# A change to a kernel

A Trainium2 kernel in raw Bass. Each change is traced through the code before it is run; then its result is given, and at the end why.

## The inputs

From the reference program:

~~~python
D_MODEL = 1024
BATCH = 1
SEQ = 256
DEPTH = 1
D_MIX = D_MODEL
RWKV_WIDTH = D_MIX // 2
RWKV_HEAD_DIM = 64
RWKV_HEADS = RWKV_WIDTH // RWKV_HEAD_DIM
DECAY_LORA = 64
ICLR_LORA = 64
GATE_LORA = 128
GLA_V_WIDTH = D_MIX - RWKV_WIDTH
GLA_HEADS = 4
GLA_DV = GLA_V_WIDTH // GLA_HEADS
GLA_DK = GLA_DV // 2
GLA_K_WIDTH = GLA_HEADS * GLA_DK
GLA_GATE_LORA = 16
GLA_TAU = 16.0
GLA_CHUNK = 16
N_GROUPS = 4
EXPERTS_PER_GROUP = 8
N_EXPERTS = N_GROUPS * EXPERTS_PER_GROUP
TOP_K = 2
D_EXPERT = 512
MOE_BLOCK = 128
RMS_EPS = 1e-6
RWKV_GN_EPS = 64e-5
RWKV_SPLITS = (RWKV_WIDTH, RWKV_WIDTH, RWKV_WIDTH, DECAY_LORA, DECAY_LORA, ICLR_LORA, ICLR_LORA, GATE_LORA)
GLA_SPLITS = (GLA_K_WIDTH, GLA_K_WIDTH, GLA_V_WIDTH, GLA_GATE_LORA, GLA_GATE_LORA, GLA_V_WIDTH)
RWKV_COLS = sum(RWKV_SPLITS)
D_IN_PROJ = RWKV_COLS + sum(GLA_SPLITS)
DEPTH_2 = 2
N_EVEN = (DEPTH_2 + 1) // 2
N_ODD = DEPTH_2 // 2
Q_BLOCK = 128
EPS = 1e-6
SB_HEADS = 8
SB_HEAD_DIM = 64
MLA_HEADS = 8
def setup_inputs(seed=0):
    out = dict(first_inputs(seed))
    for name, value in second_inputs(seed + 1).items():
        if name != "x":
            out[name + "_2"] = value
    return out
def setup_inputs(seed=0):
    import zlib
    import numpy as np
    out = dict(_drawn_inputs(seed))
    spreads = {}
    factors = {'rw_ln_b': 4.122,
     'moe_b_coarse': 3.5,
     'moe_b_fine': 3.016,
     'att_q_latent_norm_2': 5.425,
     'att_kv_latent_norm_2': 3.754,
     'att_q_norm_2': 3.385,
     'att_k_norm_2': 4.162,
     'ssm_norm_2': 42.958,
     'ssm_a_re_2': 200.0,
     'dffn_norm_2': 5.68,
     'moe_norm_2': 4.348,
     'ssm_a_im_2': 2.9,
     'ssm_log_dt_2': 2.913,
     'ssm_b_re_2': 2.863,
     'ssm_b_im_2': 3.255,
     'ssm_c_re_2': 2.995,
     'ssm_c_im_2': 2.827}
    for name, (base, spread) in spreads.items():
        noise = np.random.default_rng([zlib.crc32(name.encode()), seed]).standard_normal(out[name].shape)
        drawn = base * np.exp(spread * noise) if base else spread * noise
        out[name] = jnp.asarray(drawn.astype(out[name].dtype))
    for name, factor in factors.items():
        out[name] = (out[name] * factor).astype(out[name].dtype)
    return out
~~~

## The kernel

This version passes the check below. Parts that the changes do not touch are left out, as marked.

~~~python
from contextlib import ExitStack
import numpy as np
import concourse.bass as bass
from concourse import mybir
F32 = mybir.dt.float32
ALU = mybir.AluOpType
ACT = mybir.ActivationFunctionType
AXX = mybir.AxisListType.X
P = 128
T = 256
TT = T // P
D = 1024
# ... lines 13 to 39 left out
CAP = P
HALF = CAP // 2
QUART = CAP // 4
THIRDS = 3 * QUART
ROOM = (CAP, THIRDS, THIRDS, HALF, HALF, HALF, QUART, HALF)
WIDE = sum(w > HALF for w in ROOM)
# ... lines 46 to 51 stand in the diff
def load_place(n, j):
    return PLACES[n % len(PLACES)][j]
def load_count(n, j):
    return n // len(PLACES) + 1
# ... lines 56 to 69 left out
def constants():
# ... lines 71 to 76 left out
    k = {"ident": eye}
# ... lines 78 to 113 left out
class Ring:
    def __init__(self, banks, filled, emptied, stages):
        self.banks, self.filled, self.emptied = banks, filled, emptied
        self.at, n = {}, 0
# ... lines 118 to 121 left out
    def bank(self, n):
        return self.banks[n % len(self.banks)]
    def claim(self, pe, n):
        if n >= len(self.banks):
            pe.wait_ge(self.emptied, n - len(self.banks) + 1)
        return self.bank(n)
    def claim_two(self, pe, n, after=-1):
        pe.wait_ge(self.emptied, max(n - len(self.banks) + 2, after + 1))
        return self.bank(n), self.bank(n + 1)
    def take(self, eng, n):
        eng.wait_ge(self.filled, n + 1)
        return self.bank(n)
    def landed(self, eng, n):
        eng.wait_ge(self.emptied, n + 1)
class Own:
    def __init__(self, eng, sem):
        self.eng, self.sem, self.n = eng, sem, 0
# ... lines 139 to 145 left out
def block_kernel(nc, a, out):
    ctx = ExitStack()
    with ctx:
        def sb(name, shape, dt=F32, stack=None):
            return (stack or ctx).enter_context(nc.sbuf_tensor(name, shape, dt))
        def sem(name):
            return ctx.enter_context(nc.semaphore(name))
# ... lines 153 to 158 left out
        x_sb = sb("x_sb", [P, TT, D])
# ... lines 160 to 179 left out
        ident = cst("ident")
        low = ctx.enter_context(nc.psum_tensor("low", [P, 4, 512], F32))
        high = ctx.enter_context(nc.psum_tensor("high", [P, 4, 512], F32))
        psum = [low[:, i, :] for i in range(4)] + [high[:, i, :] for i in range(4)]
# ... lines 184 to 215 left out
        S = sb("S", [P, NCH, 4, HD], stack=rw)
# ... lines 217 to 225 left out
        both = xn[:, 0, 0:2 * T].rearrange("p (a b) -> p a b", a=2)
# ... lines 227 to 304 left out
        group = range(WIDE, LAST)
        xg4 = hT[:, :, :].rearrange("p a b -> p (a b)").rearrange("p (l q c) -> p l q c", l=N_E2 - 1 - WIDE, q=KT)
# ... lines 307 to 331 left out
        sel4 = yq[:, :].rearrange("p (l t c) -> p l t c", l=N_E2 - 1 - WIDE, t=TT)
        hTl = sb("hTl", [P, 4, QUART], stack=ffn)
        rank_o = sb("rank_o", [P, TT, N_E2], stack=ffn)
        wexp_o = sb("wexp_o", [P, TT, N_E2], stack=ffn)
# ... lines 336 to 340 left out
        selTh = hact[:, 0, 3, :]
        yacch = sg[:, :, :].rearrange("p a b -> p (a b)")
# ... lines 343 to 421 left out
        s5_arg = sem("s5_arg")
        s5_val = sem("s5_val")
        s5_mat = sem("s5_mat")
# ... lines 425 to 431 stand in the diff
            for kind, count in (("w", 2), ("x", 2)) if l < NLEV else (("w", 2), ("xt", 1)):
                for t in range(TT):
                    inv_at[kind, l, t] = inv_len
# ... lines 435 to 466 left out
        wout = Ring([S_.bank(S_.at["rw1_tam"] + i) for i in (2, 0, 3, 1)], wout_filled, wout_emptied, [("out", 4)])
# ... lines 468 to 540 left out
        class Mixed:
            def __init__(self):
                self.filled, self.emptied = sem("mixed_filled"), sem("mixed_emptied")
                self.gate_filled, self.silu = sem("mixed_gate_filled"), sem("mixed_silu")
                self.sel_ready, self.up_copied = sem("mixed_sel_ready"), sem("mixed_up_copied")
# ... lines 546 to 551 stand in the diff
                self.seq = [(wide if n in WIDE_AT else half).pop(0) for n in range(UNITS)]
                self.at = {u: n for n, u in enumerate(self.seq)}
                self.chosen = sorted([k for k in range(N_E2) if k not in group[1:]], key=self.first)
                stages = []
                for k in self.gathers(-1):
                    stages.append((("x", k), self.banks_of(k)))
                for n in range(UNITS + 1):
                    if n:
                        stages.append((("hT", n - 1), 1))
                    if n < UNITS:
                        stages.append((("hid", n), 1))
                    stages += [(("z", k), 4) for k in self.scatters(n)]
# ... lines 564 to 566 left out
                stages += [(("z", k), 4) for k in self.scatters(UNITS + 1)]
                self.ring = Ring(psum[0:4], self.filled, self.emptied, stages)
            def wide(self, k):
                return k < WIDE
# ... lines 571 to 574 left out
            def ends(self, n):
                return n >= 0 and self.seq[n][1] == NFC - 1
# ... lines 577 to 582 left out
            def scatters(self, n):
                return [k for k in range(N_E2) if self.at[k, NFC - 1] + 2 == n]
            def lane(self, k):
                return k if self.wide(k) else (k - WIDE + 1) % (N_E2 - WIDE)
            def choice(self, k):
                if k in group:
                    return sel4[:, k - group[0]]
# ... lines 590 to 594 left out
            def gates_before(self, n):
                return sum(self.wide(k) for k, _ in self.seq[:n])
            def wide_before(self, n):
                return max(i for i in range(n) if self.wide(self.seq[i][0]))
# ... lines 599 to 666 left out
        def _(sp):
# ... lines 668 to 674 left out
            sp.dma_start(x_sb[:, 0, :], a["x"][0, 0:P, :]).then_inc(x_in, 16)
            sp.dma_start(ident, a["con"][:, 0:P]).then_inc(first_in, 16)
            sp.dma_start(par[:], a["par"]).then_inc(first_in, 16)
            sp.dma_start(x_sb[:, 1, :], a["x"][0, P:T, :]).then_inc(x_second, 16)
# ... lines 679 to 775 left out
            def fixed(n, j):
                s = load_place(n, j)
                sp.dma_start(flat_slot(s), (g2_, u2_, d2_)[j][FIXED * NFC + mix2.seq[n][1]]).then_inc(slot_in[s], 16)
# ... lines 779 to 804 left out
            def chunk(n, j):
                k, c = mix2.seq[n]
# ... lines 807 to 816 left out
            for n in range(3, UNITS + 1):
                if n < UNITS:
# ... lines 819 to 821 left out
                    chunk(n, 1)
                if n > 3:
                    sp.wait_ge(down_read, N_E1 + NFC + n - 3)
                    chunk(n - 1, 2)
# ... lines 826 to 832 stand in the diff
        def _(pe):
            def mm(o, l, r, start=True, stop=True):
                return nc.tensor.matmul(o, l, r, start=start, stop=stop)
            def keep_busy(b, n):
                for _ in range(n):
                    mm(b[:, 0:T], ident, con[:, C0["before"][0]:C0["before"][0] + T])
            def turn(name, t):
                pe.wait_ge(normed, TT * NORMS.index(name) + t + 1)
                for j in range(2):
                    b = V.claim(pe, tile_item(name, t, j))
                    for q in range(4):
                        c = (4 * j + q) * P
                        last = nc.tensor.transpose(b[:, q * P:q * P + P], xn[:, t, c:c + P], ident)
# ... lines 846 to 848 left out
            def turn_piece(name, t, j):
                b = V.claim(pe, piece_item(name, t, j))
                for q in range(4):
                    c = (4 * j + q) * P
                    last = nc.tensor.transpose(b[:, q * P:q * P + P], x_sb[:, t, c:c + P], ident)
# ... lines 854 to 917 left out
            for d in range(DIRS):
                pe.wait_ge(gl_ops, d + 1)
                b = S_.claim(pe, S_.at[f"gl{d}_kt"])
                for t in range(TT):
                    for k in range(2):
                        last = nc.tensor.transpose(b[:, t * T + k * P:t * T + k * P + P],
                                                   gKh[:, d, k, t * P:t * P + P], ident)
                last.then_inc(S_.filled, 1)
                two = [V.claim(pe, V.at[f"gl{d}_q"] + e) for e in range(2)]
                for t in range(TT):
                    for k in range(2):
                        q, tk = (2 * t + k) * P, slice(t * P, t * P + P)
# ... lines 930 to 1007 left out
            half = [slice(64 * c, 64 * c + 64) for c in range(2)]
            def operands(d, t):
                b = S_.claim(pe, S_.at[f"rw{d}_tr"] + 3 * t)
                for r in range(2):
                    for k in range(4):
                        for e in half:
                            j = (4 * r + k) * 64
                            last = mm(b[e, j:j + 64], ARd[d][e, k, t, 0, half[r]], ident[e, e])
                last.then_inc(S_.filled, 1)
                for i in range(2):
                    b = S_.claim(pe, S_.at[f"rw{d}_tr"] + 3 * t + 1 + i)
                    for k in range(4):
                        last = nc.tensor.transpose(b[:, k * P:k * P + P], BKhd[d][:, i, k, t * P:t * P + P], ident)
                    last.then_inc(S_.filled, 1)
            def products(d, n, t, i, ks=range(4), ring=V):
                two = ring.claim_two(pe, n)
                for q, k in enumerate(ks):
                    for e in range(2):
                        for c in range(2):
                            tk = slice(t * P + 64 * c, t * P + 64 * c + 64)
# ... lines 1028 to 1031 left out
            def local(d, t):
                n = V.at[f"rw{d}_l"] + 4 * t
                two = V.claim_two(pe, n)
                for k in range(4):
                    for e in range(2):
                        for c in range(2):
                            tk = slice(t * P + 64 * c, t * P + 64 * c + 64)
# ... lines 1039 to 1043 left out
            def values():
                pe.wait_ge(shifted, 7)
                for t in range(TT):
                    b = S_.claim(pe, S_.at["vt"] + t)
                    for k in range(4):
                        last = nc.tensor.transpose(b[:, k * P:k * P + P], pT[:, 8 + k, t * P:t * P + P], ident)
                    last.then_inc(S_.filled, 1)
            def solved(d, fill):
# ... lines 1052 to 1070 left out
                def turned_X(l, t):
                    b = S_.claim(pe, turned_item(d, l, t))
                    for k in range(4):
                        last = nc.tensor.transpose(b[:, k * P:k * P + P],
                                                   X[:, t, 2 * k:2 * k + 2, :].rearrange("p a b -> p (a b)"), ident)
# ... lines 1076 to 1308 left out
            def dense(x):
# ... lines 1310 to 1322 left out
                if x is moe2:
# ... lines 1324 to 1330 left out
                    for s in range(UNITS // six * six, UNITS):
# ... lines 1332 to 1345 left out
            def gathered(x):
                def hidden(bank, b, half, parity, arrived_, at=None):
                    j = (3 * parity if at is None else at) + half
                    pe.wait_ge(slot_in[j], 16 * arrived_)
                    for q in range(KT):
                        last = mm(psum[bank % 4][:, :], xgT[:, b, q, :], k_block(j, q), q == 0, q == KT - 1)
                    last.then_inc(x.x_filled, 1)
                def gather(n, b, bank):
                    for j in range(2):
                        if n is not None:
                            pe.wait_ge(x.x_emptied, n + j - 3)
                        o = psum[(bank + j) % 4]
# ... lines 1358 to 1363 left out
                def turn_hidden(n, bank, up_item):
                    pe.wait_ge(x.x_emptied, up_item + 1)
                    o = psum[bank % 4]
                    for f in range(4):
                        last = nc.tensor.transpose(o[:, f * CAP:f * CAP + CAP], hsb[:, f * P:f * P + P], ident)
# ... lines 1369 to 1394 left out
                def one(i, k, base, first, last):
# ... lines 1396 to 1399 left out
                    for c in range(x.nfc):
# ... lines 1401 to 1432 left out
                        if c == min(1, x.nfc - 1):
# ... lines 1434 to 1437 left out
                            for t in range(TT):
                                r = nc.tensor.transpose(o[:, t * P:t * P + P], sel[:, b, t, :], ident)
# ... lines 1440 to 1445 left out
                up_item = n - len(x.items(False, True)) + x.items(False, True).index(f"up{x.nfc - 1}")
# ... lines 1447 to 1453 left out
            def mixed_hidden(n, part):
                m, ring = mix2, mix2.ring
                k, c = m.seq[n]
# ... lines 1457 to 1461 left out
                if m.wide(k) and part == 0 and m.gates_before(n):
                    before = m.wide_before(n)
                    pe.wait_ge(m.silu, before + 1)
                    if ROOM[m.seq[before][0]] == THIRDS:
                        ring.landed(pe, ring.at["hid", before])
                if ROOM[k] == CAP:
# ... lines 1468 to 1473 left out
                if ROOM[k] == THIRDS and part == 0:
                    gate, up = mixed_weights(n, 0), mixed_weights(n, 1)
                    for q in range(KT):
                        for i in range(4):
                            c_ = slice(QUART * min(i, 2), QUART * min(i, 2) + QUART)
# ... lines 1479 to 1482 left out
                if ROOM[k] == THIRDS:
# ... lines 1484 to 1494 left out
                else:
                    o = ring.bank(ring.at["hid", n])
                if ROOM[k] == QUART:
# ... lines 1498 to 1511 left out
            def packed(x):
                m, ring, weights, hidden = mix2, mix2.ring, mixed_weights, mixed_hidden
                def turn_hidden(n):
                    ring.landed(pe, ring.at["hid", n])
                    o = ring.claim(pe, ring.at["hT", n])
                    w = ROOM[m.seq[n][0]]
                    for f in range(4):
                        last = nc.tensor.transpose(o[:, f * w:f * w + w], hsb[0:w, f * P:f * P + P], ident[0:w, 0:w])
                    last.then_inc(ring.filled, 1)
                def down_proj(n):
                    k, c = m.seq[n]
                    w = weights(n, 2)[:].rearrange("p a b -> p (a b)").rearrange("p (t n) -> p t n", t=4)
                    ring.landed(pe, ring.at["hT", n])
                    lane = m.lane(k)
                    if m.wide(k) and c == 0 and lane:
                        pe.wait_ge(m.y_emptied, 2 * lane)
                    if ROOM[k] == CAP:
# ... lines 1529 to 1534 left out
                    elif ROOM[k] == THIRDS:
                        for f in range(4):
                            for i in range(4):
                                c_ = slice(QUART * min(i, 2), QUART * min(i, 2) + QUART)
# ... lines 1539 to 1549 left out
                    else:
                        if c == 0 and lane:
                            pe.wait_ge(m.yh_emptied, lane)
                        for f in range(2 if ROOM[k] == QUART else 0):
# ... lines 1554 to 1558 left out
                        for f in range(0 if ROOM[k] == QUART else 4):
# ... lines 1560 to 1563 left out
                        if c == NFC - 1:
                            last.then_inc(m.yh_filled, 1)
                    if c < NFC - 1:
                        last.then_inc(down_read, 1)
                def scatter(k):
                    if m.wide(k):
                        pe.wait_ge(m.y_emptied, 2 * m.lane(k) + 2)
# ... lines 1571 to 1599 stand in the diff
                        scatter(k)
                    for k in m.gathers(n):
                        gather_mixed(k)
                    for j in m.parts(n):
# ... lines 1604 to 1609 stand in the diff
                m, ring = quads1, quads1.ring
                def weights(e, j):
                    pe.wait_ge(slot_in[weight_slot(e, j)], weight_load(e, j))
                    return weight_slot(e, j)
                def hidden(e):
                    g, c = e // 4, slice(QUART * (e % 4), QUART * (e % 4) + QUART)
# ... lines 1616 to 1625 left out
                def turn_hidden(e, n):
                    pe.wait_ge(m.hid_ready, n)
                    o = ring.claim(pe, ring.at["hT", e])
                    for f in range(4):
                        last = nc.tensor.transpose(o[:, f * QUART:f * QUART + QUART], hq[:, f * P:f * P + P],
                                                   ident[0:QUART, 0:QUART])
# ... lines 1632 to 1650 left out
                def turn_choice(g):
                    pe.wait_ge(m.sel_weighted, g + 1)
                    o = ring.claim(pe, ring.at["selT", g])
                    for t in range(TT):
                        last = nc.tensor.transpose(o[:, t * P:t * P + P], sel[:, g % 2, t, :], ident)
# ... lines 1656 to 1680 left out
                keep_busy(ring.claim(pe, ring.at["z", m.groups - 1]), 4)
                scatter(m.groups - 1)
                keep_busy(V.claim(pe, tile_item("att", 0)), 4)
# ... lines 1684 to 1693 left out
            def gather_mixed(k):
                m, ring = mix2, mix2.ring
                pe.wait_ge(m.sel_ready, m.chosen.index(k) + 1)
                src, width = m.choice(k), ROOM[k]
# ... lines 1698 to 1707 left out
            def gather_part(j):
                m, ring = mix2, mix2.ring
                n = HALF * len(group)
                pe.wait_ge(m.sel_ready, m.chosen.index(group[0]) + 1)
                o = ring.claim(pe, ring.at["xg", j])
                for q in range(2):
                    c = (2 * j + q) * P
                    for t in range(TT):
                        last = mm(o[:, q * n:q * n + n], xn[:, t, c:c + P], sel4[:, :, t, 0:HALF], t == 0, t == 1)
                last.then_inc(ring.filled, 1)
            def experts(x, rank_item, count_item, *sparse):
# ... lines 1719 to 1726 left out
                keep_busy(psum[7], 2 if x is moe1 else 1)
# ... lines 1728 to 1734 left out
                keep_busy(psum[7], 2 if x is moe1 else 3)
                V.landed(pe, count_item if x is moe1 else tile_item("route2", 1))
                pe.wait_ge(normed, TT * NORMS.index("ln2" if x is moe1 else "moe") + TT)
# ... lines 1738 to 1748 left out
            keep_busy(psum[5], 2)
# ... lines 1750 to 1752 left out
            keep_busy(V.claim(pe, tile_item("att", 0)), 5)
            for t in range(TT):
                turn("att", t)
                if t == 0:
                    keep_busy(S_.claim(pe, S_.at["lat"]), 4)
# ... lines 1758 to 1766 left out
            for j in range(2):
                b = V.claim(pe, V.at["lat"] + j)
                for k in range(2 - j):
                    for t in range(TT):
                        c = (2 * j + k) * P
                        last = nc.tensor.transpose(b[:, k * T + t * P:k * T + t * P + P], lat[:, t, c:c + P], ident)
# ... lines 1773 to 1815 left out
            def turn_pair(hp):
                pe.wait_ge(p_ready, hp + 1)
                for k in range(2):
                    b = S_.claim(pe, S_.at[f"turned{hp}"] + k)
                    for i in range(3):
                        last = nc.tensor.transpose(b[:, i * P:i * P + P], mp[hp % 2][:, k, i * P:i * P + P], ident)
# ... lines 1822 to 2022 left out
        def _(act):
            own = Own(act, act_own)
            def f(o, i, func, bias=0.0, scale=1.0, **k):
                return nc.scalar.activation(o, i, func, bias=bias, scale=scale, **k)
            def root(name, o, i):
                act.wait_ge(meansq, ROOTS.index(name) + 1)
# ... lines 2029 to 2064 left out
            for d in range(DIRS):
                b = S_.take(act, S_.at[f"gl{d}_kt"])
                f(gKt[:, d].rearrange("p a b -> p (a b)"), b[:, :], ACT.Copy).then_inc(S_.emptied, 1)
# ... lines 2068 to 2165 left out
            for t in range(TT):
                b = V.take(act, V.at["mixT"] + t)
                f(hT[:, 0:4, t * P:t * P + P], b[:, :].rearrange("p (k c) -> p k c", k=4), ACT.Copy
                  ).then_inc(V.emptied, 1)
            def gates(phase, n, credit, filled, emptied, done, blocks=range(4)):
                for h in blocks:
                    act.wait_ge(filled, n + h + 1)
                    act.wait_ge(emptied, n + h - 1 + credit)
                    b = V.bank(phase + h)
# ... lines 2175 to 2189 left out
            def square_piece(t, c):
                cols = slice(c * 512, c * 512 + 512)
                f(xn[:, t, cols], x_sb[:, t, cols], ACT.Square, accum_out=st[:, 2 * t + c:2 * t + c + 1]
                  ).then_inc(piece_squared, 1)
            def scale_tile(name, t):
                act.wait_ge(scaled_by, (0 if name == "ln2" else 2) + t + 1)
                f(xn[:, t, :], x_sb[:, t, :], ACT.Copy, scale=st[:, 84 + t:85 + t]).then_inc(normed, 1)
# ... lines 2197 to 2207 left out
            def quads(x):
                m, ring = quads1, quads1.ring
                def hid(e, n, before):
                    b = ring.take(act, ring.at["hid", e])
                    act.sem_inc(gate_read, 1)
                    act.sem_inc(gu_read, 1)
                    if before is not None:
                        ring.landed(act, ring.at["hid", before])
                    f(part[:, 0, :], b[2 * QUART:CAP, :], ACT.Copy).then_inc(m.hid_copied, 1)
                    act.wait_ge(m.gate_sum, n)
                    f(sgx[0:QUART, :], gq[:, :], ACT.Silu).then_inc(m.silu, 1)
                for e, before in zip(Y_ORDER, (None, *Y_ORDER)):
# ... lines 2220 to 2227 left out
                    act.sem_inc(down_read, 1)
                    if before is not None:
                        ring.landed(act, ring.at["y", before])
                    f(part[:, 1, :], b[2 * QUART:CAP, :], ACT.Copy).then_inc(m.y_copied, 1)
# ... lines 2232 to 2235 left out
            for t in range(TT):
                unread = xgT[:, t, :, :].rearrange("p a b -> p (a b)")
                for c in range(2):
                    cols = slice(c * 512, c * 512 + 512)
                    act.wait_ge(half_scaled, 2 * t + c + 1)
                    f(unread[:, cols], x_sb[:, t, cols], ACT.Square, accum_out=st[:, 2 * t + c:2 * t + c + 1])
# ... lines 2242 to 2252 left out
            def stick_copied(hp):
                for k in range(2):
                    b = sticks.take(act, sticks.at[f"z{hp}"] + k)
                    f(sz[hp][:, k, :], b[:, 0:3 * P], ACT.Copy).then_inc(sticks.emptied, 1)
# ... lines 2257 to 2267 left out
            def probabilities(hp):
                act.wait_ge(maxed, hp + 1)
                for k in range(2):
                    for q, c in enumerate((slice(0, P), slice(P, 3 * P))):
# ... lines 2272 to 2324 left out
            for u in range(NFC):
                gates(V.at["ffn"], V.at["ffn"] + 4 * u, 0, V.filled, V.emptied, silu_done, range(1))
                if 0 < u < NFC:
# ... lines 2328 to 2330 left out
                    f(shared_sum[:, :], b[:, :], ACT.Copy).then_inc(first_copied, 1)
# ... lines 2332 to 2346 left out
            for jj in range(4):
                b = V.take(act, V.at["u"] + jj)
                f(uT[:, jj, :, :], in_steps(b[:, 0:T]), ACT.Copy).then_inc(V.emptied, 1)
# ... lines 2350 to 2373 left out
            def packed(x):
                m, ring = mix2, mix2.ring
                for n, (k, c) in enumerate(m.seq):
                    rows_ = slice(0, ROOM[k])
# ... lines 2378 to 2382 left out
                    act.sem_inc(gate_read, 1)
                    if n:
                        ring.landed(act, ring.at["hid", n - 1])
                    if ROOM[k] == QUART:
                        f(part[:, 0, :], src[HALF:CAP, :], ACT.Copy).then_inc(m.quart_copied, 1)
                        act.wait_ge(m.quart_sum, c + 1)
                        f(sgx[QUART:HALF, :], part[0:QUART, 1, :], ACT.Silu).then_inc(m.silu, 1)
                        continue
                    f(sgx[rows_, :], src[rows_, :], ACT.Silu).then_inc(m.silu, 1)
# ... lines 2392 to 2397 stand in the diff
            own = Own(pool, pool_own)
            gps = nc.gpsimd
            def mul(o, x, y):
# ... lines 2401 to 2420 left out
            pool.sem_inc(rw_kd, 1)
# ... lines 2422 to 2433 left out
            pool.sem_inc(rw_side, 1)
# ... lines 2435 to 2442 left out
            pool.sem_inc(cum, 1)
# ... lines 2444 to 2452 left out
            pool.sem_inc(rw_side, 1)
            do(gps.tensor_tensor(kds[:, :, :], kds[:, :, :], w, ALU.add))
            do(mul(kds[:, :, :], kds[:, :, :], pT[:, 0:4, :]))
            pool.sem_inc(rk_ready, 1)
# ... lines 2457 to 2476 left out
        def _(dve):
# ... lines 2478 to 2481 left out
            def ts(o, x, s1, op0, s2=None, op1=None):
                return vec.tensor_scalar(o, x, s1, s2, op0, op1) if op1 is not None else \
                    vec.tensor_scalar(o, x, s1, None, op0)
# ... lines 2485 to 2498 left out
            def rooted_(name):
                dve.wait_ge(rooted, ROOTS.index(name) + 1)
            def mean_square(name, i, o, n, eps):
                signal(ts(o, i, 1.0 / n, ALU.mult, eps, ALU.add), meansq, ROOTS.index(name) + 1)
            def sum_squares(t, c):
                cols = slice(c * 512, c * 512 + 512)
                own.settle()
                own(vec.tensor_tensor_reduce(out=xn[:, t, cols], in0=x_sb[:, t, cols], in1=x_sb[:, t, cols], scale=1.0,
# ... lines 2507 to 2511 left out
            def mean(name, t):
                own.settle()
                signal(ts(st[:, 4 + t:5 + t], st[:, 2 * t + 1:2 * t + 2], st[:, 2 * t:2 * t + 1], ALU.add, 1.0 / D, ALU.mult),
                       meansq, ROOTS.index(f"{name}{t}") + 1)
            def scale(name, t):
                rooted_(f"{name}{t}")
                do(vec.reciprocal(st[:, 84 + t:85 + t], st[:, 6 + t:7 + t]))
                signal(ts(xn[:, t, :], x_sb[:, t, :], st[:, 84 + t:85 + t], ALU.mult), normed,
                       TT * NORMS.index(name) + t + 1)
# ... lines 2521 to 2533 left out
            def add_out(item, name):
                for t in range(TT):
                    for c in range(2):
                        n = out_item(item, 2 * t + c)
                        b = V.take(dve, n)
                        o = x_sb[:, t, c * 512:c * 512 + 512]
# ... lines 2540 to 2575 left out
            for d in range(DIRS):
                way = slice(None, None, -1) if d else slice(None)
# ... lines 2578 to 2673 left out
            dve.sem_inc(V.emptied, 2)
            dve.sem_inc(meansq, 1)
            def sums(d, ks):
                way = slice(None, None, -1) if d else slice(None)
                S_.landed(dve, lora_item(d, 0) + 1)
                for k in ks:
                    c = slice(k * T, k * T + T)
# ... lines 2681 to 2690 left out
            dve.sem_inc(cum, 1)
# ... lines 2692 to 2703 left out
            dve.sem_inc(rw_ops, 1)
# ... lines 2705 to 2719 left out
            def finished(t):
# ... lines 2721 to 2727 left out
                dve.sem_inc(tile_mixed, 1)
            for d in range(DIRS):
# ... lines 2730 to 2771 left out
                if d == 0:
# ... lines 2773 to 2778 left out
                    dve.sem_inc(rw_turned, 1)
# ... lines 2780 to 2784 left out
                for c in range(2):
                    b = V.take(dve, V.at[f"rw{d}_r"] + c)
                    tk = slice(64 * c, 64 * c + 64)
# ... lines 2788 to 2809 left out
                carried(V.at[f"rw{d}_ya"], order[1] // 2, slice(64 * (order[1] % 2), 64 * (order[1] % 2) + 64))
# ... lines 2811 to 2813 left out
                carried(V.at[f"rw{d}_y"], order[2] // 2, slice(0, P))
# ... lines 2815 to 2821 left out
            dve.sem_inc(mixed, 1)
# ... lines 2823 to 2826 left out
            def piece_mean(name, t):
                dve.wait_ge(piece_squared, (0 if name == "ln2" else 4) + 2 * t + 2)
                do(ts(st[:, 4 + t:5 + t], st[:, 2 * t + 1:2 * t + 2], st[:, 2 * t:2 * t + 1], ALU.add, 1.0 / D, ALU.mult))
                signal(ts(st[:, 4 + t:5 + t], st[:, 4 + t:5 + t], EPS, ALU.add), meansq, ROOTS.index(f"{name}{t}") + 1)
# ... lines 2831 to 2834 left out
            def add_mixed(n):
                t, c = n // 2, n % 2
                b = wout.take(dve, n)
                o = x_sb[:, t, c * 512:c * 512 + 512]
# ... lines 2839 to 2881 left out
            def unit_hidden(hid, n, silus, parity, blocks):
                vf, ve, vp, done = hid
                for f in blocks:
                    dve.wait_ge(vf, n + f + 1)
                    dve.wait_ge(done, silus + f + 1)
                    b = V.bank(vp + f)
                    tt(hact[:, parity, f, :], b[:, T:2 * T], sg[:, f % 2, :], ALU.mult).then_inc(ve, 1)
            def unit_out(out_, sn, credit, weight, added=None):
                sf, se, sp_ = out_
                dve.wait_ge(se, sn + credit)
                for t in range(TT):
                    for c in range(2):
                        dve.wait_ge(sf, sn + 2 * t + c + 1)
                        b = S_.bank(sp_ + 2 * t + c)
                        o = x_sb[:, t, c * 512:c * 512 + 512]
# ... lines 2897 to 2900 left out
                dve.sem_inc(down_read, 1)
            def unit(hid, out_, n, sn, credit, silus, parity, weight):
                unit_hidden(hid, n, silus, parity, range(4))
                dve.sem_inc(gu_read, 1)
                dve.sem_inc(gate_read, 1)
                unit_out(out_, sn, credit, weight)
            def dense(x):
# ... lines 2908 to 2913 left out
                dve.sem_inc(x.hid_emptied, 4)
                dve.sem_inc(x.out_emptied, 4)
                if x is moe2:
                    for u, (k, c) in enumerate(mix2.seq):
# ... lines 2918 to 2924 stand in the diff
                        e = u = 2 * i + s
                        unit((x.hid_filled, x.hid_emptied, 0, x.dense_silu), (x.out_filled, x.out_emptied, 0),
                             4 * u, 4 * u, 4, 4 * u, s, lambda t: wexp[:, t, bass.ds(e, 1)])
                dve.wait_ge(x.out_emptied, 4 + 4 * x.count * x.nfc)
            def gathered(x):
# ... lines 2930 to 2934 left out
                def take(n):
                    dve.wait_ge(x.x_filled, n + 1)
                def places(n, bank, b):
                    for j in range(2):
                        take(n + j)
                        for k in range(4):
                            c = 4 * j + k
                            ins = ts(xgT[:, b, c, :], psum[(bank + j) % 4][:, k * CAP:k * CAP + CAP], pcol(gain, c),
                                     ALU.mult)
                        ins.then_inc(x.x_emptied, 1)
                def outputs(e):
# ... lines 2946 to 2948 left out
                    dve.sem_inc(down_read, 1)
                def add(e):
                    dve.wait_ge(x.z_emptied, 4 * e + 2)
                    for j in range(4):
                        t, c = j // 2, j % 2
                        dve.wait_ge(x.z_filled, 4 * e + j + 1)
                        o = x_sb[:, t, c * 512:c * 512 + 512]
                        ins = stt_(o, psum[6 + j % 2][:, :], wexp[:, t, bass.ds(e, 1)], o, ALU.mult, ALU.add)
                        ins.then_inc(x.z_emptied, 1)
                def one(i, k, base, first, last):
# ... lines 2959 to 2964 left out
                    for c in range(x.nfc):
                        dve.wait_ge(x.silu, x.nfc * e + c + 1)
                        dve.sem_inc(gate_read, 1)
                        dve.sem_inc(x.x_emptied, 1)
# ... lines 2969 to 2974 left out
                        dve.sem_inc(gu_read, 1)
# ... lines 2976 to 2984 left out
                dve.sem_inc(x.y_emptied, 2)
                dve.sem_inc(x.z_emptied, 2)
# ... lines 2987 to 2996 left out
            def packed(x):
                m, ring = mix2, mix2.ring
                def turned_hidden(n):
                    b = ring.take(dve, ring.at["hT", n])
                    w = ROOM[m.seq[n][0]]
                    if m.wide(m.seq[n][0]):
# ... lines 3003 to 3006 left out
                def gated(n):
                    b = ring.take(dve, ring.at["hid", n])
                    k, c = m.seq[n]
                    w = ROOM[k]
# ... lines 3011 to 3016 left out
                    elif w == THIRDS:
                        c = sum(ROOM[k] == THIRDS for k, _ in m.seq[:n + 1])
# ... lines 3019 to 3026 left out
                    dve.sem_inc(gu_read, 1)
                def outputs(n):
                    k, c = m.seq[n]
                    lane = m.lane(k)
                    if ROOM[k] == THIRDS:
                        dve.wait_ge(m.y_filled, 2 * lane + 1)
                        vec.tensor_copy(yacc[0:THIRDS, 0:512], psum[4][0:THIRDS, :])
                        vec.tensor_copy(yacc[HALF:THIRDS, 512:1024], psum[4][THIRDS:CAP, :]).then_inc(m.y_emptied, 1)
                        dve.wait_ge(m.y_filled, 2 * lane + 2)
                        o = yacc[0:HALF, 512:1024]
                        signal(vec.tensor_copy(o, psum[5][0:HALF, :]), m.y_half, sum(w == THIRDS for w in ROOM[:k + 1]))
                        tt(o, psum[5][HALF:CAP, :], o, ALU.add).then_inc(m.y_emptied, 1)
                    elif m.wide(k):
                        for h in range(2):
                            dve.wait_ge(m.y_filled, 2 * lane + h + 1)
# ... lines 3042 to 3048 stand in the diff
                        t, c = j // 2, j % 2
# ... lines 3050 to 3058 stand in the diff
                    vec.tensor_copy(dst[0:r, :], b[0:r, 0:T]).then_inc(ring.emptied, 1)
                for n in range(UNITS + 1):
                    for k in m.gathers(n):
# ... lines 3062 to 3067 stand in the diff
                        gated(n)
                    if m.ends(n - 1):
                        outputs(n - 1)
                    for k in m.scatters(n):
                        add(k)
                    for k in m.gathers(n):
                        places_mixed(k)
                    for j in m.parts(n):
# ... lines 3076 to 3083 stand in the diff
                    b = ring.take(dve, ring.at["x", g] + j)
                    tt(xgT[:, g % 2, 4 * j:4 * j + 4, :], b[:, :].rearrange("p (q c) -> p q c", q=4),
                       spread(pcol("ln2", 4 * j, 4), P), ALU.mult).then_inc(ring.emptied, 1)
            def quads(x):
# ... lines 3088 to 3093 left out
                def halves(o, b, i, j):
                    rows_ = slice(QUART * j, QUART * j + QUART)
                    return tt(o, b[rows_, :], part[rows_, i, :], ALU.add)
                def add(g):
                    for j in range(4):
                        t, c = j // 2, j % 2
                        b = ring.take(dve, ring.at["z", g] + j)
                        o = x_sb[:, t, c * 512:c * 512 + 512]
                        tt(o, b[:, :], o, ALU.add).then_inc(ring.emptied, 1)
                        if g == m.groups - 1:
                            ring.landed(dve, ring.at["z", g] + j)
                            half_scale(t, c)
# ... lines 3106 to 3119 left out
                for n, e in enumerate(Y_ORDER):
# ... lines 3121 to 3153 left out
                    rows_ = slice(QUART * j, QUART * j + QUART)
# ... lines 3155 to 3166 left out
            def rooms(b):
# ... lines 3168 to 3175 left out
                dve.sem_inc(V.emptied, 1)
            def enough_room():
# ... lines 3178 to 3182 left out
                own(ts(cnt[:, 1:2], cnt[:, 1:2], WIDE + 0.5, ALU.is_ge))
                own(ts(cnt[:, 3:4], cnt[:, 3:4], sum(w > QUART for w in ROOM[0:LAST]) + 0.5, ALU.is_ge))
                do(ts(cnt[:, 2:3], cnt[:, 2:3], sum(w == CAP for w in ROOM) + 0.5, ALU.is_ge))
# ... lines 3186 to 3204 left out
            def choose_mixed(k):
                m = mix2
                dst, width, copies = m.choice(k), *((ROOM[k], 1) if m.wide(k) else (HALF, 2))
# ... lines 3208 to 3213 left out
            def choose_group():
                n = len(group) - 1
                for t in range(TT):
                    for i in range(2):
                        tt(sel4[:, 0:n, t, i * HALF:i * HALF + HALF], tiled(cst("iota")[:, 0:HALF], n),
                           spread(rank_o[:, t, WIDE:WIDE + n], HALF), ALU.is_equal)
                    ins = ts(by_expert(sel4[:, n, t, :]), tiled(cst("iota")[:, 0:QUART], 4),
                             rank_o[:, t, WIDE + n:WIDE + n + 1], ALU.is_equal)
# ... lines 3222 to 3228 left out
            def places_mixed(k, banks=None):
                m, ring = mix2, mix2.ring
                dst, width = m.gathered(k), ROOM[k]
# ... lines 3232 to 3237 left out
            def ranks(x, item):
# ... lines 3239 to 3242 left out
                dve.sem_inc(V.emptied, 1)
                do(ts(rank[:, :, 0:n], rank[:, :, 0:n], -1.0, ALU.add))
            scaled = hact[:, :, :, :].rearrange("p t a b -> p t (a b)")
            def half_scale(t, c):
                cols = slice(c * 512, c * 512 + 512)
                tt(scaled[:, t, cols], x_sb[:, t, cols], row("lnf")[:, cols], ALU.mult).then_inc(half_scaled, 1)
# ... lines 3249 to 3267 left out
            def half_means(t):
# ... lines 3269 to 3276 left out
                signal(ts(b, b, st[:, 4 + t:5 + t], ALU.mult, EPS, ALU.add), meansq,
                       ROOTS.index(f"halves{t}") + 1)
            def half_norm(t):
                r = slice(32 + 2 * t, 34 + 2 * t)
# ... lines 3281 to 3283 left out
                signal(ts(xn[:, t, :], scaled[:, t, :], st[:, r.start + 1:r.stop], ALU.mult), normed,
                       TT * NORMS.index("att") + t + 1)
# ... lines 3286 to 3293 left out
            for t in range(TT):
                own(ts(x_sb[:, t, :], scaled[:, t, :], st[:, 32 + 2 * t:33 + 2 * t], ALU.mult))
            own.settle()
            dve.sem_inc(mixed, 1)
# ... lines 3298 to 3382 left out
            def attempts(hp):
# ... lines 3384 to 3391 left out
                dve.sem_inc(w_arg, 1)
            def normalised(hp):
# ... lines 3394 to 3399 left out
                dve.sem_inc(p_ready, 1)
# ... lines 3401 to 3576 left out
            def products_added(u):
# ... lines 3578 to 3601 left out
                dve.sem_inc(down_read, 1)
# ... lines 3603 to 3610 left out
            for u in range(NFC + 1):
# ... lines 3612 to 3619 left out
                if u < NFC:
# ... lines 3621 to 3624 left out
                    dve.sem_inc(gu_read, 1)
# ... lines 3626 to 3638 left out
            dve.sem_inc(s5_lagged, 1)
# ... lines 3640 to 3794 left out
~~~

## The check

Each version is built for the chip and then run in the instruction-level simulator with its race detector on. The run must end, and the outputs must be finite and agree with the reference within bounds. A version can fail by a data race, a semaphore race, a deadlock, NaN or inf, wrong values, a read of memory that it has not written, or a refusal by the build. The simulator fills memory that was never written with NaN and refuses most reads of bytes that still belong to an earlier tile. The race detector takes semaphore waits and drains, with what follows from them, as order. Queue order serves between TensorE's matmuls and transposes, except in the row-tile case below; on another engine it does not order a compute instruction's write after an earlier compute instruction's read, whatever the distance. It also counts as data races, when nothing orders them, two engines on one PSUM bank and 32-partition quadrant, reads included; two matmuls from different row tiles of one tiling mode into one bank and quadrant; and two Pool instructions in which different Q7 cores both read or both write the same 16 partitions, the cores being counted from each operand's start partition. A wait on an engine's compute instruction covers its earlier compute instructions. Most reads of SBUF or PSUM bytes last written under another tensor's name are refused, padding included.

## Change 1, to the kernel above

~~~diff
--- before.py
+++ after.py
@@ -46,6 +46,7 @@
 UNITS = N_E2 * NFC
 FIXED = 0
 LAST = N_E2 - 1
+FINAL = ROOM.index(QUART)
 WIDE_AT = (10, 12, 15, 18, 23, 24, 27, 33, 34, 35, 38, 41, 42, 44, 45, 46, 47, 48, 50, 51, 52)
 PARTS = 4
 PLACES = ((8, 0, 3), (1, 2, 5), (7, 6, 4))
@@ -425,7 +426,7 @@
         s5_lagged = sem("s5_lagged")
         s5_state = sem("s5_state")
         glu_sig = sem("glu_sig")
-        out_ready = sem("out_ready")
+        out_ready, out_ready_odd = sem("out_ready"), sem("out_ready_odd")
         out_done = sem("out_done")
         inv_at, inv_len = {}, 0
         for l in range(2, NLEV + 1):
@@ -546,6 +547,7 @@
                 self.up_sum, self.y_half = sem("mixed_up_sum"), sem("mixed_y_half")
                 self.y_filled, self.y_emptied = sem("mixed_y_filled"), sem("mixed_y_emptied")
                 self.quart_copied, self.quart_sum = sem("mixed_quart_copied"), sem("mixed_quart_sum")
+                self.last_weighted, self.last_half = sem("mixed_last_weighted"), sem("mixed_last_half")
                 self.yh_filled, self.yh_emptied = sem("mixed_yh_filled"), sem("mixed_yh_emptied")
                 wide = [(k, c) for k in range(WIDE) for c in range(NFC)]
                 half = [(k, c) for k in (LAST, *range(WIDE, LAST)) for c in range(NFC)]
@@ -826,7 +828,7 @@
             parts = out[0].rearrange("(t p) (c d) -> p t c d", p=P, c=2)
             for j in range(4):
                 t, c = j // 2, j % 2
-                sp.wait_ge(out_ready, j + 1)
+                sp.wait_ge(out_ready_odd if c else out_ready, t + 1)
                 sp.dma_start(parts[:, t, c, :], x_sb[:, t, c * 512:c * 512 + 512]).then_inc(out_done, 16)
             sp.wait_ge(out_done, 64)
         @block.tensor
@@ -1571,29 +1573,42 @@
                     else:
                         pe.wait_ge(m.yh_emptied, m.lane(k) + 1)
                     ring.landed(pe, ring.at["selT", k])
+                    if k == FINAL:
+                        pe.wait_ge(m.last_half, 1)
                     for j in range(4):
                         t, c = j // 2, j % 2
-                        o = ring.claim(pe, ring.at["z", k] + j)
+                        o = ring.bank(ring.at["z", k] + j) if k == FINAL else ring.claim(pe, ring.at["z", k] + j)
                         if m.wide(k):
                             r = slice(0, ROOM[k])
                             last = mm(o[:, :], selT[r, t * P:t * P + P], yacc[r, c * 512:c * 512 + 512])
                         else:
                             r = slice(64 * c, 64 * c + 64)
-                            last = mm(o[:, :], selTh[r, t * P:t * P + P], yacch[r, :])
+                            last = mm(o[:, :], selTh[r, t * P:t * P + P], yacch[r, :], k != FINAL, True)
                         last.then_inc(ring.filled, 1)
+                def carry_over(j):
+                    if j == 0:
+                        pe.wait_ge(m.last_weighted, 2)
+                    t, c = j // 2, j % 2
+                    mm(ring.claim(pe, ring.at["z", FINAL] + j)[:, :], ident, x_sb[:, t, c * 512:c * 512 + 512], True, False)
                 def turn_choice(k):
                     o = ring.claim(pe, ring.at["selT", k])
+                    if k == FINAL:
+                        pe.wait_ge(m.last_weighted, 1)
                     src, r = m.choice(k), ROOM[k] if m.wide(k) else CAP
                     for t in range(TT):
                         last = nc.tensor.transpose(o[0:r, t * P:t * P + P], src[:, t, 0:r], ident)
                     last.then_inc(ring.filled, 1)
                 for n in range(UNITS + 1):
+                    if n == UNITS - 1:
+                        keep_busy(psum[7], 4)
                     if 0 < n < UNITS:
                         hidden(n, 0)
                     if n:
                         turn_hidden(n - 1)
                     if n < UNITS:
                         hidden(n, 1)
+                    for j in {UNITS - 1: (0, 1), UNITS: (2,)}.get(n, ()):
+                        carry_over(j)
                     if n:
                         down_proj(n - 1)
                     for k in m.scatters(n):
@@ -1604,6 +1619,7 @@
                         gather_part(j)
                     for k in m.turns(n):
                         turn_choice(k)
+                carry_over(3)
                 for k in m.scatters(UNITS + 1):
                     scatter(k)
             def quads(x):
@@ -2392,6 +2408,11 @@
                     if ROOM[k] == THIRDS:
                         b = ring.take(act, ring.at["hid", n])
                         f(part[:, 0, :], b[HALF:CAP, :], ACT.Copy).then_inc(m.up_copied, 1)
+                act.wait_ge(m.yh_filled, m.lane(FINAL) + 1)
+                f(yacch[:, 256:512], psum[6][:, 256:512], ACT.Copy).then_inc(m.last_half, 1)
+                for t in range(TT):
+                    b = ring.take(act, ring.at["z", FINAL] + 2 * t + 1)
+                    f(x_sb[:, t, 512:1024], b[:, :], ACT.Copy).then_inc(out_ready_odd, 1)
             either(act, moe2, True, dense, packed)
         @block.gpsimd
         def _(pool):
@@ -2918,7 +2939,8 @@
                         unit((x.hid_filled, x.hid_emptied, 0, x.dense_silu), (x.out_filled, x.out_emptied, 0),
                              4 * u, 4 * u, 4, 4 * u, u % 2, lambda t: wexp_o[:, t, k:k + 1])
                     dve.wait_ge(x.out_emptied, 4 + 4 * UNITS)
-                    dve.sem_inc(out_ready, 4)
+                    dve.sem_inc(out_ready, 2)
+                    dve.sem_inc(out_ready_odd, 2)
                     return
                 with dve.Fori(0, x.count * x.nfc // 2) as i:
                     for s in range(2):
@@ -3042,7 +3064,8 @@
                             vec.tensor_copy(yacc[:, h * 512:h * 512 + 512], psum[4 + h][:, :]).then_inc(m.y_emptied, 1)
                     else:
                         dve.wait_ge(m.yh_filled, m.lane(k) + 1)
-                        vec.tensor_copy(yacch[:, :], psum[6][:, :]).then_inc(m.yh_emptied, 1)
+                        part_ = slice(0, 256 if k == FINAL else 512)
+                        vec.tensor_copy(yacch[:, part_], psum[6][:, part_]).then_inc(m.yh_emptied, 1)
                     dve.sem_inc(down_read, 1)
                 def add(k):
                     for j in range(4):
@@ -3050,9 +3073,14 @@
                         b = ring.take(dve, ring.at["z", k] + j)
                         o = x_sb[:, t, c * 512:c * 512 + 512]
                         stt_(o, b[:, :], wexp_o[:, t, k:k + 1], o, ALU.mult, ALU.add).then_inc(ring.emptied, 1)
-                        if k == m.scatters(UNITS + 1)[-1]:
-                            ring.landed(dve, ring.at["z", k] + j)
-                            dve.sem_inc(out_ready, 1)
+                    if k == m.seq[UNITS - 4][0]:
+                        ring.landed(dve, ring.at["z", k] + 3)
+                        dve.sem_inc(m.last_weighted, 1)
+                def weigh_last():
+                    for t in range(TT):
+                        o = sel4[:, FINAL - WIDE, t, :]
+                        last = ts(o, o, wexp_o[:, t, FINAL:FINAL + 1], ALU.mult)
+                    last.then_inc(m.last_weighted, 1)
                 def turned_choice(k):
                     b = ring.take(dve, ring.at["selT", k])
                     dst, r = (selT, ROOM[k]) if m.wide(k) else (selTh, CAP)
@@ -3062,6 +3090,8 @@
                         choose_mixed(k)
                     if 0 in m.parts(n):
                         choose_group()
+                    if n == m.at[FINAL, 1]:
+                        weigh_last()
                     if n:
                         turned_hidden(n - 1)
                     if n < UNITS:
@@ -3076,8 +3106,10 @@
                         places_part(j)
                     for k in m.turns(n):
                         turned_choice(k)
-                for k in m.scatters(UNITS + 1):
-                    add(k)
+                for j in (0, 2):
+                    t = j // 2
+                    b = ring.take(dve, ring.at["z", FINAL] + j)
+                    vec.tensor_copy(x_sb[:, t, 0:512], b[:, :]).then_inc(out_ready, 1)
             def places(g):
                 ring = quads1.ring
                 for j in range(2):
~~~

### Trace

1. The diff, hunk by hunk.
   - `FINAL = ROOM.index(QUART)`.
   - `out_ready` is split by column half into `out_ready` and `out_ready_odd`.
   - New semaphores `last_weighted` and `last_half`.
   - SP waits `t + 1` on the semaphore for its half.
   - PE `scatter(FINAL)` waits for `last_half`, uses `ring.bank` in place of `claim`, and has start=False.
   - New PE `carry_over(j)` multiplies ident by x_sb into the z banks. `turn_choice(FINAL)` gets a wait, and `keep_busy(psum[7], 4)` is added at n = UNITS-1.
   - ACT copies psum[6] columns 256:512 to yacch, then z+1 and z+3 to x_sb.
   - The dense branch increments both output semaphores by 2.
   - DVE `outputs` narrows its psum[6] copy to columns 0:256 for FINAL. `add` increments `last_weighted`.
   - `weigh_last` scales sel4 in place. The last `add` becomes two copies out of z+0 and z+2.

2. Constants. ROOM = (128, 96, 96, 64, 64, 64, 32, 64), so WIDE = 3, FINAL = 6, LAST = 7 and N_E2 = 8. WIDE_AT has 21 entries = 3 × NFC, so NFC = 7 and UNITS = 56. The half order is 7, 3, 4, 5, 6. The positions not in WIDE_AT at the end are 39, 40, 43, 49, 53, 54, 55, so (6, 0..6) sit there. `at[6,1]` = 40. seq[52] = (2, 6), so `scatters(54)` = [2] and `scatters(57)` = [6].

3. `last_weighted`. Does the second increment come after every other add to x_sb? `m.seq[UNITS - 4][0]` = 2, and expert 2 is the last added before 6 (expert 5 ends at 37 and is added at 39). `ring.landed(dve, ring.at["z", k] + 3)` precedes the `sem_inc`. Value 1 is `weigh_last` (n = 40) and value 2 is n = 54. Both come from DVE, and the landed wait on a later DVE instruction covers the first, so neither PE wait can be met by the wrong increment.

4. `weigh_last`. Is sel4 lane 3 still needed unweighted? `gather_part` reads it for the whole group before expert 3 is computed, and DVE takes those ring banks before 40, so the PE reads are ordered. Scaling by `wexp_o[:, t, 6]` is per token, the token being the partition, which matches `stt_` in `add`. Whether `turns` puts expert 6 at or after n = 40 is in left-out lines. scatter(5) at 39 still reads selTh, which makes an earlier turn unlikely.

5. Ring positions. Let z of 6 start at M. By the stages, M-1 = hT55, M-2 = hid55, M-3 = hT54 and M-4 = z2+3, if the omitted lines add nothing this late. carry_over(0) at n = 55 needs emptied ≥ M-3, given by add(2). carry_over(1) needs M-2, given by turned_hidden(54) on DVE. carry_over(2) at n = 56 needs M-1 (gated(55)). carry_over(3) needs M (turned_hidden(55)). None waits on a later PE instruction, so no cycle appears.

6. Accumulation. Each carry is a full-bank start=True with K = 128. Does another matmul clear the bits before the scatter? hT55 goes to bank M+3, the down projection to psum[6] and keep_busy to psum[7]. carry_over(3) follows hT55 and its evacuation. So start=False adds w·y onto x, as the PSUM page describes for the bits. The carry uses the 128-row mode and the scatter a 64-row mode, so they are not two row tiles of one mode.

7. keep_busy on psum[7] at n = 55. If wide gates were there, the last is unit 52. PE has waited for hid 53 to be emptied at n = 54, which stands behind ACT's later silu. No reader remains.

8. psum[6] for FINAL. lane(6) = (6-3+1) % 5 = 4. DVE at n = 56 runs `dve.wait_ge(m.yh_filled, m.lane(k) + 1)`, value 5, then `vec.tensor_copy(yacch[:, part_], psum[6][:, part_])` over columns 0:256. ACT after its loop runs `act.wait_ge(m.yh_filled, m.lane(FINAL) + 1)`, also 5, then `f(yacch[:, 256:512], psum[6][:, 256:512], ACT.Copy)`. Is anything between the two? The ACT copy increments `last_half`, for which only PE waits. The DVE copy increments `yh_emptied`, for which again only PE waits, in scatter. ACT waits for neither.

9. Could an earlier wait order them? ACT's last loop trip (n = 55) ends with the silu. DVE's gated(55) follows that silu, and the value 5 comes from PE down_proj(55) at n = 56, after both. Both engines are released by the same increment, so the copies are concurrent. psum[6] is one 2 KiB bank: 512 fp32 columns over all 128 partitions. The columns are disjoint, but all four quadrants of one bank are shared. The Trainium skill's page "PSUM — Partial Sum Buffer" says a ScalarE read together with a VectorE read of one bank and quadrant collides even at disjoint columns. The stated detector counts this pair too, reads included.

10. The remaining output path. ACT takes z+1 and z+3 while DVE takes z+0 and z+2: four distinct ring banks. PE reads of x_sb in the carries precede the scatter increments that both takers wait for. The x_sb halves are disjoint, and SP waits 1 then 2 on each semaphore. Dense gives 2 and 2. yacch's old readers, scatter(5) on PE, precede `yh_filled` = 5. These places close.

11. Weighing. The carried sum, the weights and the output semaphores hold on the printed lines. The split evacuation of psum[6] puts ACT and DVE on one bank with no order on any schedule. The only open points are omitted lines about turns. The forecast is a PSUM bank conflict between the two half copies of psum[6], reported as a data race.

Verdict before the run: it fails with a data race (chance of passing: 5 in 100).

### Result

The version failed with a data race.

~~~text
PsumBankConflict: PSUM bank conflict (core 0): Activation READ(high) and the earlier DVE READ(high) both use PSUM bank 6, partitions 0-31, and nothing orders them: the earlier instruction is DVE instruction #1440 and engine Activation is only synchronized with DVE instructions through #1439.
Prior Instruction I-15822 : DVE TensorCopy wait:S[mixed_yh_filled]>=5 out=[dt.float32@sg_set:[[512, 128], [1, 256]]] in=[dt.float32@high_set+1024:[[2048, 128], [1, 256]]]  update:S[mixed_yh_emptied]++1
Current Instruction I-12198 : ACT Activation wait:S[mixed_yh_filled]>=5 out=[dt.float32@sg_set+256:[[512, 128], [1, 256]]] in=[dt.float32@high_set+1280:[[2048, 128], [1, 256]], 0, 1, 0] func=ActivationFunctionType.Copy  update:S[mixed_last_half]++1
~~~

## Trying a fix

Step 9 found it: DVE #1440 (I-15822, columns 0:256) and ACT I-12198 (columns 256:512) both wait only for `mixed_yh_filled` >= 5 and read bank 6. The repair must order them; ACT can wait for `yh_emptied`, already incremented by the DVE copy, keeping the split.

~~~diff
--- before.py
+++ after.py
@@ -2409,5 +2409,5 @@
                         b = ring.take(act, ring.at["hid", n])
                         f(part[:, 0, :], b[HALF:CAP, :], ACT.Copy).then_inc(m.up_copied, 1)
-                act.wait_ge(m.yh_filled, m.lane(FINAL) + 1)
+                act.wait_ge(m.yh_emptied, m.lane(FINAL) + 1)
                 f(yacch[:, 256:512], psum[6][:, 256:512], ACT.Copy).then_inc(m.last_half, 1)
                 for t in range(TT):
~~~

The half experts hold lanes 0 to 4, so `yh_emptied` = 5 comes only from DVE's copy for `FINAL`. That copy waited for `yh_filled` = 5, so ACT is ordered after PE too. DVE waits for nothing from ACT before it, so no cycle arises. The remaining risk is a fault hidden behind this stop: the final scatter accumulates with 64-row operands on a 128-row carry, and the copies to `x_sb` follow it. Chance of passing: 87 in 100.

The patched version passed the check.

The run confirms that ACT's wait on `yh_emptied` orders the two reads and that no hidden fault stops the simulator; the version was not run on a chip. It cures the fault but gives up the overlap of the half copies. "The repair must order them" is too strong: one engine or separate quadrants would do. "DVE waits for nothing from ACT" is false: by step 9 `gated(55)` follows ACT's silu, which precedes the new wait.

## Why change 1 failed

The deciding rule is that two engines may not use one PSUM bank and 32-partition quadrant unordered, reads included. The check and the skill's PSUM page both give it. Before the change DVE alone copied the half experts' output out of `psum[6]`, in one full-width instruction per expert, so that output had no second reader.

A chip can be harmed too, when the two copies overlap in time. The page reports ScalarE-read against VectorE-read raising `PSUM_COLLISION` on 20 of 20 executes, disjoint columns included, with wrong data in most colliding reads.

The trace in hindsight. The forecast was right, for the reported cause. Steps 8 and 9 decided it, and both hold: the completion semaphores were followed to PE only, and the half-width split was recognised as one bank. Step 4 rested on left-out lines for the turn of expert 6, step 5 on there being no omitted late ring stages, and step 7 on an "if" about gates in `psum[7]`. Step 11's "The only open points are omitted lines about turns" is therefore false: it leaves out the open points of steps 5 and 7. The patched version keeps `carry_over`, `weigh_last`, the start=False scatter and the split output semaphores, and it passed, so those doubts are settled for the simulator only.

To carry over. When one PSUM evacuation is split between ScalarE and VectorE by columns, check whether both halves lie in one 2 KiB bank and quadrant. If they do, find a wait, or a chain of waits, that orders one copy's completion before the other's start, since a shared start semaphore orders neither. The same holds for any two of TensorE, ScalarE and VectorE on one bank and quadrant, reads and writes alike.
